# A change to a kernel

A Trainium2 kernel in raw Bass. Each change is traced through the code before it is run; then its result is given, and at the end why.

## The inputs

From the reference program:

~~~python
D_MODEL = 1024
BATCH = 1
SEQ = 512
DEPTH = 1
ATTN_WIDTH = D_MODEL // 2
ATTN_HEAD_DIM = 64
ATTN_QK_DIM = ATTN_HEAD_DIM // 2
ATTN_HEADS = ATTN_WIDTH // ATTN_HEAD_DIM
POOL_WIDTH = D_MODEL // 4
POOL_WINDOWS = (2, 4, 8, 16)
POOL_GROUPS = len(POOL_WINDOWS)
POOL_GROUP_DIM = POOL_WIDTH // POOL_GROUPS
CONV_WIDTH = D_MODEL // 4
CONV_GROUPS = 4
CONV_K = 3
MIX_WIDTH = ATTN_WIDTH + POOL_WIDTH + CONV_WIDTH
IN_WIDTH = 3 * ATTN_WIDTH + POOL_WIDTH + 3 * CONV_WIDTH
D_FF = ((8 * D_MODEL // 3 + 255) // 256) * 256
Q_BLOCK = 128
EPS = 1e-6
N_MEM = 256
BLOCK = 128
FOX_HEADS = 8
FOX_HD = 64
SWA_HEADS = 8
SWA_KV_HEADS = 2
SWA_HD = 64
WINDOW = 128
MEM_HEADS = 4
MEM_HD = 128
N_BRANCH = 3
PEER_HEADS = 8
N_KEYS = 128
N_EXPERTS = N_KEYS * N_KEYS
PEER_QD = 256
PEER_TOPK = 16
PEER_CHUNK = 128
NEG_INF = -1e30
FOX_W = FOX_HEADS * FOX_HD
SWA_W = SWA_HEADS * SWA_HD
SWA_KV_W = SWA_KV_HEADS * SWA_HD
MEM_W = MEM_HEADS * MEM_HD
_drawn_inputs = setup_inputs
def setup_inputs(seed=0):
    out = dict(first_inputs(seed))
    for name, value in second_inputs(seed + 1).items():
        if name != "x":
            out[name + "_2"] = value
    return out
def setup_inputs(seed=0):
    import zlib
    import numpy as np
    out = dict(_drawn_inputs(seed))
    spreads = {}
    factors = {'lambda_q1': 8.0,
     'lambda_k1': 8.0,
     'lambda_q2': 5.238,
     'lambda_k2': 8.0,
     'norm1_g_2': 5.862,
     'b_gate_2': 8.0,
     'fox_q_g_2': 8.0,
     'fox_k_g_2': 8.0,
     'swa_q_g_2': 8.0,
     'swa_k_g_2': 8.0,
     'swa_sinks_2': 37.2,
     'mem_norm_g_2': 8.0,
     'mem_q_g_2': 8.0,
     'mem_k_g_2': 8.0,
     'norm2_g_2': 40.035}
    for name, (base, spread) in spreads.items():
        noise = np.random.default_rng([zlib.crc32(name.encode()), seed]).standard_normal(out[name].shape)
        drawn = base * np.exp(spread * noise) if base else spread * noise
        out[name] = jnp.asarray(drawn.astype(out[name].dtype))
    for name, factor in factors.items():
        out[name] = (out[name] * factor).astype(out[name].dtype)
    return out
~~~

## The kernel

This version passes the check below. Parts that the changes do not touch are left out, as marked.

~~~python
from contextlib import ExitStack
import concourse.bass as bass
from concourse import mybir
P = 128
T = 512
QT = T // P
D = 1024
KD = D // P
DFF = 2816
FT = DFF // P
FFN_GROUPS = (8, 8, 6)
# ... lines 12 to 17 stand in the diff
TOPK = 16
CANDS = TOPK + 7 * 8 + 8
EPS = 1e-6
NEG_INF = -1e30
LAMBDA_INIT = 0.2
SLAB = 2048
PARTS = 4
PART = SLAB // PARTS
N_ADA = 6 * D // 256
ADA_FIRST = 8
ADA_LATER_AT = 10
# ... lines 29 to 38 left out
U_AT = HEADS + U_PICKS
# ... lines 40 to 59 left out
N_COLS = 0
# ... lines 61 to 72 left out
class Taken:
# ... lines 74 to 76 left out
    def take(self, sem, k=1):
        self.count[sem.name] = self.count.get(sem.name, 0) + k
        self.eng.wait_ge(sem, self.count[sem.name])
def build(nc, x_in, stream, cols_in, tables_in, mem_in, keys_in, u_rows, v_rows, out):
    g_dram = nc.dram_tensor("gates_dram", [GB, P, KEYS, GT], F32, kind="Internal").ap()
    gelu_dram = nc.dram_tensor("gelu_dram", [PAIRS, P, 2, TD], F32, kind="Internal").ap()
    with ExitStack() as ctx:
        def sb(name, shape, dt=F32):
            return ctx.enter_context(nc.sbuf_tensor(name, shape, dt))
        def sem(name):
            return ctx.enter_context(nc.semaphore(name))
        X = sb("X", [P, KD, T])
        with nc.sbuf_tensor("A_plain", [P, KD, T], F32) as A_plain:
            pass
        A_hi = sb("A_hi", [P, KD, T], F32R)
        with nc.sbuf_tensor("A_lo_plain", [P, KD, T], F32) as A_lo_plain:
            pass
        A_lo = sb("A_lo", [P, KD, T], F32R)
        with nc.sbuf_tensor("B_plain", [P, KD, T], F32) as B_plain:
            pass
        B_hi = sb("B_hi", [P, KD, T], F32R)
        with nc.sbuf_tensor("B_lo_plain", [P, KD, T], F32) as B_lo_plain:
            pass
        B_lo = sb("B_lo", [P, KD, T], F32R)
        raw = sb("raw", [P, 2, SLAB])
        with nc.sbuf_tensor("W_plain", [P, 4, SLAB], F32) as W_plain:
# ... lines 103 to 105 left out
        tab = sb("tab", [P, 512])
        ident_r = sb("ident_r", [P, P], F32R)
        col = sb("col", [P, N_COLS])
        wf_hi = sb("wf_hi", [P, KD, HEADS], F32R)
# ... lines 110 to 119 stand in the diff
            size = 1
            for n in shape:
                size *= n
            v = arena[:, start:start + size]
            if len(shape) == 2:
                v = v.rearrange("p (a b) -> p a b", b=shape[1])
            if len(shape) == 3:
                v = v.rearrange("p (a b c) -> p a b c", b=shape[1], c=shape[2])
            return v
        ident, mean_all, mean_64, mean_128 = (tab[:, i * P:(i + 1) * P] for i in range(4))
        def c_(name, i=0, n=1):
            a = COL_AT[name][0] + i
            return col[:, a:a + n]
        S = [at(512 * i, 512) for i in range(8)]
        Qt, Kt = at(4096, 4, T), at(6144, 4, T)
        V = at(8192, QT, 512)
        Ot = at(10240, 4, T)
# ... lines 137 to 141 left out
        c_row = at(15396, 1024)
# ... lines 143 to 185 left out
        v_first = (N_ADA + N_MID + PAIRS) % 2
        v_hi = [W_hi[:, v_first, :], W_hi[:, 1 - v_first, :], *(B_hi[:, 4 * i:4 * i + 4, :].rearrange("p a b -> p (a b)")
                                                                for i in range(2))]
        v_lo = [W_lo[:, v_first, :], W_lo[:, 1 - v_first, :], *(B_lo[:, 4 * i:4 * i + 4, :].rearrange("p a b -> p (a b)")
# ... lines 190 to 196 stand in the diff
        slab_half, v_half = sem("slab_half"), sem("v_half")
        slab_split = sem("slab_split")
        slab_used = sem("slab_used")
        const_loaded, table_loaded = sem("const_loaded"), sem("table_loaded")
        lin_ready = [sem(f"lin_ready{i}") for i in range(4)]
        lin_free = [sem(f"lin_free{i}") for i in range(4)]
        work_ready = [sem(f"work_ready{i}") for i in range(2)]
        work_free = [sem(f"work_free{i}") for i in range(2)]
# ... lines 205 to 207 left out
        act_step, dve_step = sem("act_step"), sem("dve_step")
        lo_ready = sem("lo_ready")
        gate_ready = sem("gate_ready")
        c_loaded, c_ready = sem("c_loaded"), sem("c_ready")
        square_ready = sem("square_ready")
# ... lines 213 to 218 stand in the diff
        hi_ready = sem("hi_ready")
        exp_ready = sem("exp_ready")
        p_ready = sem("p_ready")
        values_used = sem("values_used")
        diff_ready = sem("diff_ready")
        small_ready, small_done = sem("small_ready"), sem("small_done")
# ... lines 225 to 239 left out
        NORMS = {
# ... lines 241 to 247 left out
        HEAD_NORMS = {
# ... lines 249 to 281 left out
        def p_place(kind, u, p, turn0):
            return S[2 + u % 2] if kind == "diff" and p == 0 else bank[6 + (turn0 + u) % 2][:, :]
        L_SLOTS = {_kind: [S[0], S[1]] for _kind in BRANCHES}
        L_SLOTS["diff"] = [S[0], S[1], at(12288, 512), at(12800, 512)]
        recip_counts = at(512 * 6, 1024)
# ... lines 287 to 308 stand in the diff
                load_slab(ADA_FIRST + s, s % 2)
            for s in range(ADA_FIRST, N_ADA + 2):
# ... lines 311 to 317 stand in the diff
                for j in range(2):
                    sp.wait_ge(slab_split, s + (j - 1 - N_ADA))
                    sp.dma_start(raw[:, j, :], stream[s + j, :, :]).then_inc(slab_loaded[j], 16)
            for s in range(base - tail, base):
                sp.wait_ge(slab_split, s - 1 - N_ADA)
                sp.dma_start(raw[:, s % 2, :], stream[s, :, :]).then_inc(slab_loaded[s % 2], 16)
            def value_slab(s, j):
                slot = (base + j) % 2
                sp.wait_ge(slab_split, s + (j + base - N_ADA - 1))
                sp.dma_start(raw[:, slot, :], stream[s + (base + j), :, :]).then_inc(slab_loaded[slot], 16)
            def two_pairs(s, d):
                if s + d:
                    if s:
                        sp.wait_ge(act_ready, s + 2 * d - 2)
                else:
                    for j in range(2):
                        sp.wait_ge(g_stored[j], 8 * STORES * GB)
                for j in range(2):
                    sp.wait_ge(gelu_stored[j], s * 8 + (16 * d + 16))
# ... lines 337 to 351 left out
            for n, q in enumerate((QT - 1, *range(QT - 1))):
                sp.wait_ge(x_done, 2 * n + 2)
                sp.dma_start(out[P * q:P * q + P, :], y_tok[:, q, :]).then_inc(stored, 16)
            sp.wait_ge(stored, 16 * QT)
        @block.gpsimd
        def _(pool):
            def low_of(s):
                pool.tensor_tensor(W_lo[:, s % 2, :], raw[:, s % 2, :], W_hi[:, s % 2, :].bitcast(F32), ALU.subtract)\
# ... lines 360 to 371 stand in the diff
                def high(part):
                    cols = slice(PART * part, PART * part + PART)
                    pool.tensor_copy(W_hi[:, j, cols], raw[:, j, cols]).then_inc(slab_half, 1)
                def low(part):
                    cols = slice(PART * part, PART * part + PART)
                    pool.wait_ge(slab_half, s * PARTS + (PARTS * j + part + 1))
                    return pool.tensor_tensor(W_lo[:, j, cols], raw[:, j, cols], W_hi[:, j, cols].bitcast(F32),
                                              ALU.subtract)
                pool.tensor_tensor(beat[:, :], zero[:, :], zero[:, :], ALU.add)
                high(0)
                for part in range(1, PARTS):
                    high(part)
                    low(part - 1)
                low(PARTS - 1).then_inc(slab_split, 1)
            pool.memset(zero[:, :], 0.0).then_inc(zero_ready, 1)
            pool.wait_ge(zero_ready, 1)
# ... lines 388 to 397 stand in the diff
                for j in range(2):
                    split(s, j)
# ... lines 400 to 429 left out
        def _(pe):
            take = Taken(pe).take
            at_ = {"slab": 0, "lin": 0, "work": 0, "turn": 0, "values": 0}
            ready_in = [0, 0, 0, 0]
            mm = pe.matmul
# ... lines 435 to 448 left out
                tile_signal.append((slab_used, at_["slab"]))
                last.then_inc(slab_used, 1)
            def work():
                n = at_["work"]
                at_["work"] += 1
                if n >= 2:
                    pe.wait_ge(work_free[n % 2], n // 2)
                return n % 2
# ... lines 457 to 462 left out
            def slab():
# ... lines 464 to 479 left out
            def features_on_partitions(which, n_slabs, kts=KD, n=T, beside=iter(())):
                for _ in range(n_slabs):
                    slot = slab()
                    for m in range(2):
                        b = lin()
                        last = product(bank[b][:, 0:n], [(w_tile(slot, 256 * k + P * m), act_tile(which, k, 0, n))
# ... lines 486 to 496 stand in the diff
                        lh, ll = w_tile(slots[i // per_slab], stride * k + P * (i % per_slab))
                        rh, rl = act_tile(which, k)
                        mm(bank[b][:, :], lh, rh, start=k == ks[0], stop=False, skip_group_check=True)
                        mm(bank[b][:, :], lh, rl, start=False, stop=False, skip_group_check=True)
                        last = mm(bank[b][:, :], ll, rh, start=False, stop=k == ks[-1], skip_group_check=True)
                        if k == ks[-1]:
                            if i % per_slab < per_slab - 1:
                                lin_done(last, b)
                            else:
                                tile_signal.append((slab_used, at_["slab"] - n_slabs + 1 + i // per_slab))
                                last.then_inc(slab_used, 1)
            def tokens_on_partitions(which, n_slabs, blocks, first=0, width=256, beside=iter(())):
                for _ in range(n_slabs):
                    if width == 256:
                        slot = slab()
                    else:
                        slot = (N_ADA + at_["slab"] - 1) % 2
                    for q in range(blocks):
                        b = lin()
                        last = product(bank[b][:, 0:width], [(act_tile(which, k, P * q, P),
# ... lines 517 to 531 stand in the diff
                    b = work()
                    mm(bank[4 + b][:, 0:n], mean, S[g % 2][:, 0:n], start=True, stop=True).then_inc(work_ready[b], 1)
                g = 0
                for name in names:
                    tiles, n, mean, _ = HEAD_NORMS[name]
                    for _ in tiles:
                        yield mean_of(g, mean, n)
                        g += 1
            def attention(kind):
# ... lines 541 to 545 left out
                def scores(u):
                    h, q = us[u]
                    if kind == "fox" and q == 0:
                        b = work()
                        mm(bank[4 + b][:, :], ident[0:HEADS, h:h + 1].to_broadcast([HEADS, P]), c_heads,
                           start=True, stop=True, skip_group_check=True).then_inc(work_ready[b], 1)
                    for p in range(a["parts"]):
                        b = work()
                        w = P * (a["k1"](q) - a["k0"](q))
                        if kind == "diff":
                            rows = slice(64 * (h % 2) + 32 * p, 64 * (h % 2) + 32 * p + 32)
                            queries, keys_ = act_tile("B", h // 2, P * q, P), act_tile("A", h // 2)
                            product(bank[4 + b][:, :], [([x[rows, :] for x in queries], [x[rows, :] for x in keys_])])\
                                .then_inc(work_ready[b], 1)
                            continue
                        last = mm(bank[4 + b][:, 0:w], a["q"](h, p)[:, P * q:P * q + P],
                                  a["k"](h, p)[:, P * a["k0"](q):P * a["k1"](q)], start=True, stop=kind != "fox",
                                  skip_group_check=True)
                        if kind == "fox":
                            last = mm(bank[4 + b][:, w - P:w], ident, causal, start=False, stop=True,
                                      skip_group_check=True)
                        last.then_inc(work_ready[b], 1)
# ... lines 568 to 615 left out
                for u in range(len(us) + 3):
# ... lines 617 to 620 left out
                    if 2 <= u <= len(us) + 1:
                        turns(u - 2)
                    if u >= 3:
# ... lines 624 to 629 stand in the diff
            features_on_partitions("A", 4)
            pe.wait_ge(diff_ready, 1)
            for g in range(2):
                b = work()
                for r in range(2):
                    last = mm(bank[4 + b][64 * r:64 * r + 64, :], c_("w_pool", 64 * g, 64)[64 * r:64 * r + 64, :],
                              S[g][64 * r:64 * r + 64, :], start=True, stop=True, skip_group_check=True)
                last.then_inc(work_ready[b], 1)
            tokens_on_partitions("A", 2, QT)
# ... lines 639 to 647 stand in the diff
            stage()
            for n, g in enumerate(FFN_GROUPS):
                if n == 0:
                    behind_split("A")
# ... lines 652 to 663 left out
            for br in BRANCHES:
# ... lines 665 to 673 left out
                elif br == "swa":
                    beside = head_norm("swa_q", "swa_k")
                    features_on_partitions("A", 1, beside=beside)
                    slot = slab()
                    b = lin()
                    lin_done(product(bank[b][:, :], [(w_tile(slot, 256 * k), act_tile("A", k))
                                                     for k in range(KD)]), b)
# ... lines 681 to 688 stand in the diff
                    tokens_on_partitions("B", 2, MEM // P, beside=beside)
                stage()
                attention(br)
                behind_split("B", ks=range(4), n_slabs=1, stride=512)
# ... lines 693 to 697 left out
                    last = product(bank[b][:, :], [(w_tile(slot, 512 * k + P * m), act_tile("B", k))
                                                   for k in range(4)])
# ... lines 700 to 761 left out
            first = U_AT
# ... lines 763 to 783 left out
            for q in (QT - 1, *range(QT - 1)):
                for m in range(KD):
                    last = mm(two_banks[q][:, P * m:P * m + P], X[:, m, P * q:P * q + P], ident, start=m % 4 == 0, stop=False,
                              skip_group_check=True)
# ... lines 788 to 817 left out
        def _(act):
            take = Taken(act).take
            at_ = {"tile": 0, "work": 0, "turn": 0, "values": 0, "probs": 0}
            own = [0]
            def step(ins):
                own[0] += 1
                ins.then_inc(act_step, 1)
                act.wait_ge(act_step, own[0])
            def stage_end():
                act.drain().then_inc(act_stage, 1)
                take(dve_stage)
# ... lines 829 to 844 left out
            def root(n, to):
                w = at_["work"]
                at_["work"] += 1
                act.wait_ge(work_ready[w % 2], w // 2 + 1)
                act.activation(to[:, 0:n], bank[4 + w % 2][:, 0:n], ACT.Sqrt, bias=small[:, 0:1])\
                    .then_inc(work_free[w % 2], 1)
            def squares(name, ready=None):
                src, n, _, _, _ = NORMS[name]
                step(act.activation(small[:, 40:41], small[:, 0:1], ACT.Sqrt))
                for k in range(KD):
                    if ready:
                        ready(k)
                    if k >= 4:
                        take(square_summed)
                    act.activation(S[k % 4][:, 0:n], src[:, k, :], ACT.Square).then_inc(norm_square, 1)
# ... lines 860 to 863 left out
            def norm(name):
                src, n, _, shift, to = NORMS[name]
# ... lines 866 to 872 stand in the diff
                        take(whole_ready)
                        act.activation(A_hi[:, k, :], bank[6 + k % 2][:, :], ACT.Identity, bias=shift(k))\
                            .then_inc(hi_ready, 1)
                elif to:
                    split(KD, lambda k: bank[6 + k % 2][:, 0:n], to, n=n)
            def split(tiles, source, to, first=0, n=T):
                for k in range(tiles):
                    take(whole_ready)
                    act.activation((A_hi if to == "A" else B_hi)[:, first + k, 0:n], source(k), ACT.Copy)\
                        .then_inc(hi_ready, 1)
            def head_norm(*names, copied=()):
                tiles = [(t, HEAD_NORMS[name][1]) for name in names for t in HEAD_NORMS[name][0]]
                for i in range(len(tiles) + 1):
                    if i < len(tiles):
                        t, n = tiles[i]
                        if copied:
                            act.wait_ge(lin_free[copied[i] % 4], copied[i] // 4 + 1)
                        act.activation(S[i % 2][:, 0:n], t, ACT.Square).then_inc(square_ready, 1)
                    if i >= 1:
                        if i >= 3:
                            take(normed)
                        root(tiles[i - 1][1], S[2 + (i - 1) % 2])
                    if i == len(tiles):
                        for _ in range(min(2, len(tiles))):
                            take(normed)
                    yield
            def attention(kind):
# ... lines 900 to 906 left out
                for u in range(len(us) + 3):
                    if u < len(us):
                        h, q = us[u]
                        w = P * (a["k1"](q) - a["k0"](q))
                        for p in range(a["parts"]):
                            n = w0 + u * a["parts"] + p + (h + 1 if kind == "fox" else 0)
                            act.wait_ge(work_free[n % 2], n // 2 + 1)
# ... lines 914 to 916 left out
                            if kind == "swa":
                                act.activation(small[:, 32 + i % 4:33 + i % 4], c_("sinks", h), ACT.Exp,
                                               bias=small[:, 24 + i % 2:25 + i % 2])
                            places = len(L_SLOTS[kind])
                            act.activation(p_place(kind, u, p, turn0)[:, 0:w], L_SLOTS[kind][i % places][:, 0:w],
                                           ACT.Exp, scale=-1.0, bias=small[:, 24 + i % places:25 + i % places],
                                           accum_out=small[:, 28 + i % 4:29 + i % 4]).then_inc(exp_ready, 1)
# ... lines 924 to 940 left out
                    if kind == "diff" and u % 2 and u < len(us):
                        modulation(ADA_FIRST + u // 2)
                at_["values"] += len(us)
# ... lines 944 to 974 stand in the diff
                copy_to(pool_in[:, i, 8:8 + T])
            for i in range(2):
# ... lines 977 to 989 left out
            for c in range(2):
                for q in range(QT):
                    copy_to(V[:, q, 256 * c:256 * c + 256], width=256)
                if c == 0:
# ... lines 994 to 1006 stand in the diff
            stage_end()
            norm("ffn")
            stage_end()
            for g in FFN_GROUPS:
                for i in range(g):
# ... lines 1012 to 1014 left out
                    act.activation(B_hi[:, i, :], S[2 + i % 2], ACT.Copy).then_inc(hi_ready, 1)
# ... lines 1016 to 1027 left out
            for n_br, br in enumerate(BRANCHES):
# ... lines 1029 to 1042 left out
                if br == "fox":
# ... lines 1044 to 1046 left out
                    act.activation(forget_ln, forget_exp, ACT.Ln, bias=small[0:HEADS, 1:2]).then_inc(small_done, 1)
# ... lines 1048 to 1144 left out
            act.drain().then_inc(g_copied, 8)
# ... lines 1146 to 1152 left out
            first = U_AT
            for q, (with_tokens, between) in enumerate(U_BLOCKS):
# ... lines 1155 to 1171 left out
                for s in range(between):
                    for part in range(STORES // 2 * s, STORES // 2 * (s + 1) if s < 2 else 0):
                        store_gates(q, part)
                    gelus(first + with_tokens + s)
                first += with_tokens + between
            act.wait_ge(u_dotted, SLOTS)
# ... lines 1178 to 1184 stand in the diff
            def operand(p):
                act.wait_ge(act_ready, p + 1)
                if p >= 4:
# ... lines 1188 to 1205 left out
        def _(dve):
            take = Taken(dve).take
            at_ = {"tile": 0, "work": 0, "turn": 0, "exp": 0, "normed": 0}
            own = [0]
            def step(ins):
                own[0] += 1
                ins.then_inc(dve_step, 1)
                dve.wait_ge(dve_step, own[0])
            def stage_end():
                dve.drain().then_inc(dve_stage, 1)
                take(act_stage)
# ... lines 1217 to 1223 left out
            def work():
                w = at_["work"]
                at_["work"] += 1
                dve.wait_ge(work_ready[w % 2], w // 2 + 1)
                return w % 2, w // 2 + 1
            def root_inverse(n, to):
                w = at_["work"]
                at_["work"] += 1
                dve.wait_ge(work_free[w % 2], w // 2 + 1)
                step(dve.reciprocal(to[:, 0:n], to[:, 0:n]))
            def rest(k, source, to, first, n=T, followed=True):
                take(hi_ready)
                hi, lo = (A_hi, A_lo) if to == "A" else (B_hi, B_lo)
                ins = dve.tensor_tensor(lo[:, first + k, 0:n], source, hi[:, first + k, 0:n].bitcast(F32), ALU.subtract)
                if followed:
                    ins.then_inc(lo_ready, 1)
                    take(lo_ready)
                else:
                    step(ins)
            def norm(name, before=None):
                src, n, gain, shift, to = NORMS[name]
                w = at_["work"]
                at_["work"] += 1
# ... lines 1247 to 1255 stand in the diff
                                                 op0=ALU.mult, op1=ALU.mult).then_inc(whole_ready, 1)
                    elif k < KD:
                        dve.scalar_tensor_tensor(out=src[:, k, :], in0=src[:, k, :], scalar=gain(k), in1=root,
                                                 op0=ALU.mult, op1=ALU.mult).then_inc(x_normed, 1)
                    if to and k >= 1:
                        y = bank[6 + (k - 1) % 2][:, 0:n]
                        take(hi_ready)
                        if shift:
                            ins = dve.scalar_tensor_tensor(out=lo[:, k - 1, 0:n], in0=y, scalar=shift(k - 1),
                                                           in1=hi[:, k - 1, 0:n].bitcast(F32),
                                                           op0=ALU.add, op1=ALU.subtract)
                        else:
                            ins = dve.tensor_tensor(lo[:, k - 1, 0:n], y, hi[:, k - 1, 0:n].bitcast(F32), ALU.subtract)
                        if name == "mem":
                            step(ins)
                        else:
                            ins.then_inc(lo_ready, 1)
                            take(lo_ready)
                dve.drain().then_inc(work_free[w % 2], 1)
            def split(tiles, source, to, first=0, followed=True):
                for k in range(tiles):
                    rest(k, source(k), to, first, followed=followed)
            def head_norm(*names):
                tiles = [(t, HEAD_NORMS[name][1], HEAD_NORMS[name][3](i))
                         for name in names for i, t in enumerate(HEAD_NORMS[name][0])]
                for i, (t, n, gain) in enumerate(tiles):
                    r = S[2 + i % 2]
                    root_inverse(n, r)
                    dve.scalar_tensor_tensor(out=t, in0=t, scalar=gain, in1=r[:, 0:n], op0=ALU.mult, op1=ALU.mult)\
                        .then_inc(normed, 1)
                at_["normed"] += len(tiles)
                dve.wait_ge(normed, at_["normed"])
            def attention(kind):
# ... lines 1289 to 1292 left out
                def logits(u):
# ... lines 1294 to 1296 left out
                    if q == 0 and kind == "fox":
                        b, n = work()
                        dve.tensor_copy(ck[:, h % 2, :], bank[4 + b][:, :]).then_inc(work_free[b], 1)
# ... lines 1300 to 1303 left out
                    for p in range(a["parts"]):
# ... lines 1305 to 1311 left out
                        first, times = 3.0e38, -1.0
                        if kind == "diff":
                            bias, times = dist[:, 384 - P * q:384 - P * q + T], 2.0 ** -(h + 1)
                        elif kind == "fox":
                            bias, times = ck[:, h % 2, 0:w], 1.0
                        elif kind == "swa":
                            bias, first = swa_bias[:, h % 2, 256 - w:256], small[:, 48 + h:49 + h]
                        else:
                            bias = zero[:, :].to_broadcast([P, w])
                        dve.tensor_tensor_reduce(L, bias, s, times, first, ALU.add, ALU.min, top)\
                            .then_inc(work_free[b], 1)
                        i += 1
                def normalise(u):
# ... lines 1325 to 1332 left out
                    sums = small[:, 28 + j % 4:28 + j % 4 + parts]
# ... lines 1334 to 1338 left out
                    if kind == "diff":
                        p1 = p_place(kind, u, 1, n0)
                        step(dve.tensor_scalar(p1, p1, inv[:, 1:2], small[:, 6:7], ALU.mult, ALU.mult))
                        dve.scalar_tensor_tensor(out=S[4 + u % 2], in0=p0, scalar=inv[:, 0:1], in1=p1,
                                                 op0=ALU.mult, op1=ALU.add).then_inc(p_ready, 1)
                    else:
                        dve.tensor_scalar(S[4 + u % 2][:, 0:w], p0[:, 0:w], inv, None, ALU.mult).then_inc(p_ready, 1)
# ... lines 1346 to 1353 left out
            step(dve.memset(small[:, :], 0.0))
            dve.memset(small[:, 0:1], EPS)
            dve.memset(small[:, 1:2], 1.0)
# ... lines 1357 to 1372 stand in the diff
                step(dve.tensor_tensor(S[5][:, 32 * i:32 * i + 32], lam[:, 64 * i:64 * i + 32],
                                       lam[:, 64 * i + 32:64 * i + 64], ALU.mult))
            dve.tensor_reduce(small[:, 2:4], S[5][:, 0:64].rearrange("p (i n) -> p i n", i=2), AX, ALU.add)\
                .then_inc(small_ready, 1)
            dve.tensor_scalar(small[:, 8:12], c_("g_subln", 0, 4), 1.0 - LAMBDA_INIT, None, ALU.mult)
            dve.tensor_scalar(small[:, 16:17], c_("g_fox_q"), -(HD ** -0.5), None, ALU.mult)
# ... lines 1379 to 1403 stand in the diff
                dve.memset(conv_in[:, i, 0:1], 0.0)
                dve.memset(conv_in[:, i, 1 + T:2 + T], 0.0)
# ... lines 1406 to 1414 left out
            step(dve.drain())
            for i in range(2):
# ... lines 1417 to 1423 left out
                dve.tensor_tensor(y, y, b_gate_t[:, i, :], ALU.mult).then_inc(whole_ready, 1)
# ... lines 1425 to 1439 left out
            dve.drain().then_inc(diff_ready, 1)
            for g in range(2):
                b, n = work()
                dve.tensor_scalar(S[2 + g], bank[4 + b][:, :], c_("pool_scale", g), None, ALU.mult)\
                    .then_inc(work_free[b], 1)
                dve.wait_ge(work_free[b], n)
# ... lines 1446 to 1451 stand in the diff
            n = 2 * ADA_FIRST
# ... lines 1453 to 1462 stand in the diff
                    if gate is None:
                        tile(lambda b: dve.tensor_tensor(X[:, m, :], b[:, :], X[:, m, :], ALU.add))
                    else:
# ... lines 1466 to 1472 left out
            for g in FFN_GROUPS:
                for i in range(g):
# ... lines 1475 to 1479 left out
                    dve.drain().then_inc(whole_ready, 1)
# ... lines 1481 to 1488 left out
            for br in BRANCHES:
                skip(4)
                if br == "fox":
# ... lines 1492 to 1494 left out
                    dve.scalar_tensor_tensor(out=forget_abs, in0=forget, scalar=-1.0, in1=forget,
                                             op0=ALU.mult, op1=ALU.min).then_inc(small_ready, 1)
# ... lines 1497 to 1552 left out
            for h in range(HEADS):
                skip(2)
                for q in range(QT):
                    b, n = work()
                    c = cand[:, q % 2, :]
                    first, second = (top_v[:, q, h, TOPK * i:TOPK * i + TOPK] for i in range(2))
# ... lines 1559 to 1690 left out
    slabs = []
    def columns(w, first=0, last=None):
        for a in range(first, w.shape[1] if last is None else last, 256):
            slabs.append(_slab(w[:, a:a + 256]))
    ada = i["w_ada"][0].T.reshape(N_ADA, 2, P, D).transpose(0, 2, 1, 3).reshape(N_ADA, P, SLAB)
# ... lines 1696 to 1747 left out
        "b_ada": tiles(i["b_ada"]), "g_mix": tiles(i["g_mix"]), "g_subln": tiles(i["g_subln"]),
# ... lines 1749 to 1795 left out
~~~

## The check

Each version is built for the chip and then run in the instruction-level simulator with its race detector on. The run must end, and the outputs must be finite and agree with the reference within bounds. A version can fail by a data race, a semaphore race, a deadlock, NaN or inf, wrong values, a read of memory that it has not written, or a refusal by the build. The simulator fills memory that was never written with NaN and refuses most reads of bytes that still belong to an earlier tile.

## Change 1, to the kernel above

~~~diff
--- before.py
+++ after.py
@@ -12,6 +12,7 @@
 HEADS = 8
 HD = 64
 BUSY = 3
+HEAD_BUSY = 4
 MEM = 256
 MEM_HEADS = 4
 KEYS = 128
@@ -110,10 +111,11 @@
         wf_lo = sb("wf_lo", [P, KD, HEADS], F32R)
         mod = sb("mod", [P, 48])
         gs = sb("gs", [P, 2, KD])
-        small = sb("small", [P, 56])
+        small = sb("small", [P, 88])
         zero = sb("zero", [P, 1])
         beat = sb("beat", [P, 1])
         arena = sb("arena", [P, ARENA])
+        roots = small[:, 56:88]
         two_banks = [ctx.enter_context(nc.psum_tensor(f"banks{2 * i}", [P, 1024], F32)) for i in range(4)]
         bank = [two_banks[i // 2][:, 512 * (i % 2):512 * (i % 2) + 512] for i in range(8)]
         def at(start, *shape):
@@ -190,7 +192,7 @@
                                                                 for i in range(2))]
         y_tok = X.rearrange("p (q a) b -> p q (a b)", q=QT)
         slab_loaded = [sem("slab_loaded0"), sem("slab_loaded1")]
-        ada_loaded = [sem(f"ada_loaded{i}") for i in range(4)]
+        ada_loaded = [sem(f"ada_loaded{i}") for i in range(ADA_FIRST)]
         ada_used = sem("ada_used")
         ada_times_c = sem("ada_times_c")
         zero_ready = sem("zero_ready")
@@ -213,6 +215,7 @@
         norm_square = sem("norm_square")
         square_summed = sem("square_summed")
         root_ready = sem("root_ready")
+        root_inverted, root_spread = sem("root_inverted"), sem("root_spread")
         x_normed = sem("x_normed")
         normed = sem("normed")
         whole_ready = sem("whole_ready")
@@ -287,22 +290,23 @@
         def ada_rows(slab):
             return slab.rearrange("p (m i) -> p m i", m=2)
         c_rows = c_row.unsqueeze(1).to_broadcast([P, 2, D])
-        def ada_place(s):
-            return W_plain[:, s - 2, :] if 2 <= s < 6 else raw[:, s % 2, :]
+        ada_places = [at(4096 + SLAB * i, SLAB) for i in range(4)] + \
+            [t[:, 4 * i:4 * i + 4, :].rearrange("p a b -> p (a b)") for t in (B_plain, B_lo_plain) for i in range(2)]
+        c_psum = two_banks[0][:, :]
         tile_signal = []
+        def head_root(b, i):
+            return bank[(6, 7, 5 - b, 4 + b)[i]]
         @block.sync
         def _(sp):
             base = N_ADA + N_MID + PAIRS
             sp.dma_start(c_row, cols_in[:, N_COLS:N_COLS + D]).then_inc(c_loaded, 16)
-            for s in range(2):
-                sp.dma_start(raw[:, s, :], stream[s, :, :]).then_inc(slab_loaded[s], 16)
-            sp.dma_start(X[:, :, :], x_in.rearrange("(k p) t -> p k t", p=P)).then_inc(const_loaded, 16)
-            for s in range(4):
-                sp.dma_start(W_plain[:, s, :], stream[2 + s, :, :]).then_inc(ada_loaded[s], 16)
+            for s in range(ADA_FIRST):
+                sp.dma_start(ada_places[s], stream[s, :, :]).then_inc(ada_loaded[s], 16)
+                if s == 0:
+                    sp.dma_start(X[:, :, :], x_in.rearrange("(k p) t -> p k t", p=P)).then_inc(const_loaded, 16)
             def load_slab(n, place):
                 sp.dma_start(raw[:, place, :], stream[n, :, :]).then_inc(slab_loaded[place], 16)
-            for s in range(6, ADA_FIRST + 2):
-                sp.wait_ge(ada_used, s - 5 if s < ADA_FIRST else s - 1)
+            for s in range(ADA_FIRST, ADA_FIRST + 2):
                 load_slab(s, s % 2)
             for s in range(2, ADA_LATER_AT):
                 sp.wait_ge(slab_split, s - 1)
@@ -311,7 +315,7 @@
                 if s < ADA_FIRST + 2:
                     sp.wait_ge(slab_split, ADA_LATER_AT - 1 + s - ADA_FIRST)
                 else:
-                    sp.wait_ge(ada_used, s - 1)
+                    sp.wait_ge(ada_used, s - 1 - ADA_FIRST)
                 load_slab(ADA_LATER_AT + s, s % 2)
             tail = (base - N_ADA) % 2
             with sp.Fori(N_ADA + ADA_LATER_AT + 2, base - tail - 1, 2) as s:
@@ -360,12 +364,12 @@
                     .then_inc(slab_split, 1)
             def split_whole(s):
                 j = s % 2
-                pool.wait_ge(slab_loaded[j], (s - j) * 8 + (8 * (N_ADA - 4) + 16))
+                pool.wait_ge(slab_loaded[j], (s - j) * 8 + (8 * (N_ADA - ADA_FIRST) + 16))
                 pool.wait_ge(slab_used, s - 1)
                 pool.tensor_copy(W_hi[:, j, :], raw[:, j, :]).then_inc(slab_half, 1)
                 pool.wait_ge(slab_half, s + (IN_PARTS * (PARTS - 1) + 1))
                 low_of(s)
-            def split(s, j, ada=N_ADA - 4):
+            def split(s, j, ada=N_ADA - ADA_FIRST):
                 pool.wait_ge(slab_loaded[j], s * 8 + (8 * ada + 16))
                 if not isinstance(s, int) or s >= 2:
                     pool.wait_ge(slab_used, s + (j - 1))
@@ -388,10 +392,10 @@
             n = N_MID + 2 * PAIRS
             for s in range(0, ADA_LATER_AT, 2):
                 for j in range(2):
-                    split(s, j, ADA_FIRST - 4)
+                    split(s, j, 0)
             pool.wait_ge(c_ready, 2)
             for s in range(ADA_FIRST, N_ADA):
-                pool.wait_ge(slab_loaded[s % 2], 8 * (s - s % 2 + ADA_LATER_AT - 4) + 16)
+                pool.wait_ge(slab_loaded[s % 2], 8 * (s - s % 2 + ADA_LATER_AT - ADA_FIRST) + 16)
                 w = ada_rows(raw[:, s % 2, :])
                 pool.tensor_tensor(w, w, c_rows, ALU.mult).then_inc(ada_times_c, 1)
             with pool.Fori(ADA_LATER_AT, IN_PARTS - 1, 2) as s:
@@ -486,11 +490,13 @@
                                                          for k in range(kts)])
                         lin_done(last, b) if m == 0 else slab_done(last)
                         next(beside, None)
-            def behind_split(which, ks=range(KD), waits=range(KD), n_slabs=1, stride=256):
+            def behind_split(which, ks=range(KD), waits=range(KD), n_slabs=1, stride=256, ahead=None):
                 slots = [slab() for _ in range(n_slabs)]
                 per_slab = stride // P
                 banks = [lin() for _ in range(n_slabs * per_slab)]
                 for k in ks:
+                    if ahead and k == waits[0]:
+                        ahead()
                     if k in waits:
                         take(lo_ready)
                     for i, b in enumerate(banks):
@@ -517,15 +523,26 @@
                                                               w_tile(slot, 256 * k + first, width)) for k in range(KD)])
                         lin_done(last, b) if q < blocks - 1 else slab_done(last)
                         next(beside, None)
-            def norm(name):
-                n = NORMS[name][1]
+            def norm_sums(name):
+                blocks = NORMS[name][1] // P
                 b = work()
                 for k in range(KD):
                     take(norm_square)
-                    last = mm(bank[4 + b][:, 0:n], mean_all, S[k % 4][:, 0:n], start=k == 0, stop=k == KD - 1)
+                    for q in range(blocks):
+                        last = mm(bank[4 + b][:, q:q + 1], S[k % 4][:, P * q:P * q + P], mean_all[:, 0:1],
+                                  start=k == 0 and q == 0, stop=k == KD - 1, skip_group_check=True)
                     if k < 4:
                         last.then_inc(square_summed, 1)
                 last.then_inc(work_ready[b], 1)
+                return b, blocks
+            def norm_spread(b, blocks):
+                take(root_inverted)
+                for q in range(blocks):
+                    last = mm(bank[4 + b][:, P * q:P * q + P], roots[:, q:q + 1].to_broadcast([P, P]), ident,
+                              start=q == 0, stop=True, skip_group_check=True)
+                last.then_inc(root_spread, 1)
+            def norm(name):
+                norm_spread(*norm_sums(name))
             def head_norm(*names):
                 def mean_of(g, mean, n):
                     take(square_ready)
@@ -624,6 +641,8 @@
                         values(u - 3)
             take(const_loaded, 16 * 3)
             norm("first")
+            for _ in range(HEAD_BUSY):
+                mm(bank[2][:, :], mean_all, tab[:, :], start=True, stop=True, skip_group_check=True)
             behind_split("A")
             stage()
             features_on_partitions("A", 3)
@@ -639,9 +658,24 @@
             stage()
             attention("diff")
             stage()
-            for _ in head_norm("subln"):
-                pass
-            behind_split("B", ks=(4, 5, 6, 7, 0, 1, 2, 3), waits=range(4))
+            b = work()
+            for i in range(4):
+                take(square_ready)
+                for q in range(QT):
+                    last = mm(bank[4 + b][:, 8 * i + 2 * q:8 * i + 2 * q + 2], S[i][:, P * q:P * q + P], mean_64[:, 0:P:HD],
+                              start=i == 0 and q == 0, stop=True, skip_group_check=True)
+            last.then_inc(work_ready[b], 1)
+            def spread_heads():
+                take(root_inverted)
+                for i in range(4):
+                    for q in range(QT):
+                        for r in range(2):
+                            at_head = 8 * i + 2 * q + r
+                            last = mm(head_root(b, i)[HD * r:HD * r + HD, P * q:P * q + P],
+                                      roots[:, at_head:at_head + 1].to_broadcast([P, HD]), ident,
+                                      start=q == 0, stop=True, skip_group_check=True)
+                    last.then_inc(root_spread, 1)
+            behind_split("B", ks=(4, 5, 6, 7, 0, 1, 2, 3), waits=range(4), ahead=spread_heads)
             stage()
             features_on_partitions("B", 3)
             norm("ffn")
@@ -681,8 +715,9 @@
                     next(beside)
                     tokens_on_partitions("A", 1, QT, first=P, width=P, beside=beside)
                 else:
-                    norm("mem")
+                    sums = norm_sums("mem")
                     features_on_partitions("A", 1)
+                    norm_spread(*sums)
                     stage()
                     beside = head_norm("mem_q", "mem_k")
                     features_on_partitions("B", 2, n=MEM, beside=beside)
@@ -866,7 +901,7 @@
                 w = at_["work"]
                 at_["work"] += 1
                 act.wait_ge(work_ready[w % 2], w // 2 + 1)
-                act.activation(bank[4 + w % 2][:, 0:n], bank[4 + w % 2][:, 0:n], ACT.Sqrt, bias=small[:, 0:1])\
+                act.activation(roots[:, 0:n // P], bank[4 + w % 2][:, 0:n // P], ACT.Sqrt, bias=small[:, 0:1])\
                     .then_inc(root_ready, 1)
                 if to and shift:
                     for k in range(KD):
@@ -944,31 +979,26 @@
                 at_["probs"] += len(us)
                 at_["work"] += len(us) * a["parts"] + (HEADS if kind == "fox" else 0)
             def modulation(s):
-                act.wait_ge(ada_times_c, s + 1)
+                act.wait_ge(ada_times_c, s + 1 - ADA_FIRST)
                 for m in range(2):
-                    w = (ada_place(s) if s < ADA_FIRST else raw[:, s % 2, :])[:, D * m:D * m + D]
+                    w = raw[:, s % 2, D * m:D * m + D]
                     ins = act.activation(w, w, ACT.Copy, accum_out=mod[:, 2 * s + m:2 * s + m + 1])
                 ins.then_inc(ada_used, 1)
             def silu_of_c(n):
                 if n > 1:
                     act.dma_start(c_row, cols_in[:, N_COLS:N_COLS + D]).then_inc(c_loaded, 16)
                 act.wait_ge(c_loaded, 16 * n)
-                act.activation(c_row, c_row, ACT.Silu).then_inc(c_ready, 1)
+                act.activation(c_psum if n == 1 else c_row, c_row, ACT.Silu).then_inc(c_ready, 1)
             act.dma_start(col[:, :], cols_in[:, 0:N_COLS]).then_inc(const_loaded, 16)
             act.dma_start(tab[:, :], tables_in[:, 0:512]).then_inc(const_loaded, 16)
             silu_of_c(1)
-            for s in range(2):
-                modulation(s)
             act.wait_ge(const_loaded, 16 * 3)
             take(small_ready)
-            act.activation(small[:, 4:6], small[:, 2:4], ACT.Exp).then_inc(small_done, 1)
+            squares("first")
+            norm("first")
+            stage_end()
             act.activation(wf_hi[:, :, :], c_("w_forget", 0, 64).rearrange("p (k h) -> p k h", k=KD), ACT.Copy)\
                 .then_inc(small_done, 1)
-            squares("first")
-            for s in range(2, ADA_FIRST):
-                modulation(s)
-            norm("first")
-            stage_end()
             load(dist, "distance")
             load(recip_counts, "pool_recip")
             for i in range(2):
@@ -994,13 +1024,18 @@
                     split(2, lambda i: S[2 + i], "B", first=4)
             for i in range(4):
                 act.activation(A_hi[:, i, :], Kt[:, i, :], ACT.Copy).then_inc(hi_ready, 1)
+            act.activation(small[:, 4:6], small[:, 2:4], ACT.Exp).then_inc(small_done, 1)
             loaded()
             stage_end()
             silu_of_c(2)
             attention("diff")
             stage_end()
-            for _ in head_norm("subln"):
-                pass
+            for i in range(4):
+                act.activation(S[i], Ot[:, i, :], ACT.Square).then_inc(square_ready, 1)
+            w = at_["work"]
+            at_["work"] += 1
+            act.wait_ge(work_ready[w % 2], w // 2 + 1)
+            act.activation(roots, bank[4 + w % 2][:, 0:32], ACT.Sqrt, bias=small[:, 0:1]).then_inc(root_ready, 1)
             split(4, lambda i: Ot[:, i, :], "B")
             stage_end()
             squares("ffn", after_residual())
@@ -1178,7 +1213,7 @@
             act.activation(dots, dots, ACT.Gelu).then_inc(dots_gelu, 1)
             def high(p):
                 slab = p + N_MID + PAIRS
-                act.wait_ge(slab_loaded[slab % 2], 8 * (slab - slab % 2 + N_ADA - 4) + 16)
+                act.wait_ge(slab_loaded[slab % 2], 8 * (slab - slab % 2 + N_ADA - ADA_FIRST) + 16)
                 if p >= 4:
                     act.wait_ge(slab_used, slab - 3)
                 act.activation(v_hi[p % 4], raw[:, slab % 2, :], ACT.Copy).then_inc(v_half, 1)
@@ -1247,9 +1282,10 @@
                 root = bank[4 + w % 2][:, 0:n]
                 hi, lo = (A_hi, A_lo) if to == "A" else (B_hi, B_lo)
                 take(root_ready)
-                step(dve.reciprocal(root, root))
+                dve.reciprocal(roots[:, 0:n // P], roots[:, 0:n // P]).then_inc(root_inverted, 1)
                 if before:
                     before()
+                take(root_spread)
                 for k in range(KD + 1):
                     if k < KD and to:
                         dve.scalar_tensor_tensor(out=bank[6 + k % 2][:, 0:n], in0=src[:, k, :], scalar=gain(k), in1=root,
@@ -1357,16 +1393,15 @@
             for h in range(HEADS):
                 rows = slice(64 * (h % 2), 64 * (h % 2) + 64)
                 dve.memset(small[rows, 12 + h // 2:13 + h // 2], -(2.0 ** (h + 1)) * 32 ** -0.5)
-            def ada_product(s):
-                if 2 <= s < 6:
-                    dve.wait_ge(ada_loaded[s - 2], 16)
-                else:
-                    dve.wait_ge(slab_loaded[s % 2], 16 if s < 2 else 32)
-                w = ada_rows(ada_place(s))
-                dve.tensor_tensor(w, w, c_rows, ALU.mult).then_inc(ada_times_c, 1)
+            def first_modulations(*slabs):
+                for s in slabs:
+                    dve.wait_ge(ada_loaded[s], 16)
+                    for m in range(2):
+                        w = ada_places[s][:, D * m:D * m + D]
+                        dve.scalar_tensor_tensor(out=w, in0=w, scalar=1.0, in1=c_psum, op0=ALU.mult, op1=ALU.mult,
+                                                 accum_out=mod[:, 2 * s + m:2 * s + m + 1])
             dve.wait_ge(c_ready, 1)
-            for s in range(2):
-                ada_product(s)
+            first_modulations(0)
             take(const_loaded, 16 * 3)
             lam = c_("lambda", 0, 128)
             for i in range(2):
@@ -1379,25 +1414,26 @@
             dve.tensor_scalar(small[:, 48:56], c_("sinks", 0, 8), -1.0, None, ALU.mult)
             dve.tensor_scalar(small[:, 17:18], c_("g_swa_q"), HD ** -0.5, None, ALU.mult)
             dve.tensor_scalar(small[:, 18:19], c_("g_mem_q"), P ** -0.5, None, ALU.mult)
-            take(small_done, 2)
-            step(dve.tensor_tensor(small[:, 7:8], small[:, 5:6], small[:, 4:5], ALU.subtract))
-            dve.tensor_scalar(small[:, 6:7], small[:, 7:8], -LAMBDA_INIT, None, ALU.add)
+            biases = bank[3][:, 0:56]
+            dve.tensor_copy(biases, col[:, 0:56])
             dve.tensor_copy(ident_r[:, :], ident)
-            dve.tensor_tensor(wf_lo[:, :, :], c_("w_forget", 0, 64).rearrange("p (k h) -> p k h", k=KD),
-                              wf_hi[:, :, :].bitcast(F32), ALU.subtract)
             def gain(i, g):
                 a = 8 + 24 * i
                 return dve.scalar_tensor_tensor(out=gs[:, i, :], in0=mod[:, a:a + 8], scalar=1.0, in1=c_(g, 0, 8),
                                                 op0=ALU.add, op1=ALU.mult)
-            for s in range(2, ADA_FIRST):
-                ada_product(s)
+            first_modulations(*range(1, ADA_FIRST - 1))
             def first_modulation():
-                take(ada_used, ADA_FIRST)
+                first_modulations(ADA_FIRST - 1)
+                step(dve.drain())
                 n = 2 * ADA_FIRST
-                step(dve.tensor_tensor(mod[:, 0:n], mod[:, 0:n], c_("b_ada", 0, n), ALU.add))
-                step(gain(0, "g_mix"))
+                step(dve.tensor_tensor(mod[:, 0:n], mod[:, 0:n], biases[:, 0:n], ALU.add))
+                step(dve.scalar_tensor_tensor(out=gs[:, 0, :], in0=mod[:, 8:16], scalar=1.0, in1=biases[:, 48:56],
+                                              op0=ALU.add, op1=ALU.mult))
             norm("first", first_modulation)
             stage_end()
+            take(small_done)
+            dve.tensor_tensor(wf_lo[:, :, :], c_("w_forget", 0, 64).rearrange("p (k h) -> p k h", k=KD),
+                              wf_hi[:, :, :].bitcast(F32), ALU.subtract)
             for i in range(2):
                 dve.memset(pool_in[:, i, 0:8], 0.0)
                 dve.memset(pool_in[:, i, 8 + T:16 + T], 0.0)
@@ -1446,6 +1482,9 @@
                 dve.drain().then_inc(whole_ready, 1)
             split(2, lambda i: S[2 + i], "B", first=4, followed=False)
             split(4, lambda i: Kt[:, i, :], "A", followed=False)
+            take(small_done)
+            step(dve.tensor_tensor(small[:, 7:8], small[:, 5:6], small[:, 4:5], ALU.subtract))
+            dve.tensor_scalar(small[:, 6:7], small[:, 7:8], -LAMBDA_INIT, None, ALU.add)
             stage_end()
             attention("diff")
             take(ada_used, N_ADA - ADA_FIRST)
@@ -1453,10 +1492,19 @@
             step(dve.tensor_tensor(mod[:, n:48], mod[:, n:48], c_("b_ada", n, 48 - n), ALU.add))
             gain(1, "g_ffn")
             stage_end()
-            head_norm("subln")
-            for i in range(4):
-                dve.drain().then_inc(whole_ready, 1)
-            split(4, lambda i: Ot[:, i, :], "B")
+            w = at_["work"]
+            at_["work"] += 1
+            take(root_ready)
+            dve.reciprocal(roots, roots).then_inc(root_inverted, 1)
+            for i in range(5):
+                if i < 4:
+                    take(root_spread)
+                    o = Ot[:, i, :]
+                    dve.scalar_tensor_tensor(out=o, in0=o, scalar=small[:, 8 + i:9 + i], in1=head_root(w % 2, i)[:, :],
+                                             op0=ALU.mult, op1=ALU.mult).then_inc(whole_ready, 1)
+                if i >= 1:
+                    rest(i - 1, Ot[:, i - 1, :], "B", 0)
+            dve.drain().then_inc(work_free[w % 2], 1)
             stage_end()
             def residual(gate=None):
                 for m in range(KD):
~~~

### Trace

1. The hunks, in order.
 - `HEAD_BUSY = 4`. `small` grows from 56 to 88 columns (128 bytes), with `roots = small[:, 56:88]`.
 - `ada_loaded` becomes 8 semaphores; `root_inverted` and `root_spread` are new.
 - `ada_places` (arena 4096 to 12288, B_hi and B_lo bytes), `c_psum` (banks 0 and 1), `head_root` (banks 6, 7, 5-b, 4+b).
 - SP sends slabs 0 to 7 to `ada_places`; `raw` starts at slab 8. The `slab_loaded`, `ada_used` and `ada_times_c` constants shift.
 - PE: norm splits into sums and spread; busy matmuls use bank 2; subln is rewritten; the mem norm is spread after its features.
 - ACT: Sqrt into `roots`; modulation drops to slabs 8 and up; `wf_hi` and Exp move; subln squares go into S[0..3].
 - DVE: `first_modulations` with `accum_out`, `biases` in bank 3, `wf_lo` and lambda moved, a new subln loop.

2. Slab counts. `ADA_FIRST = 8`, `N_ADA = 24`, `ADA_LATER_AT = 10`. Slabs 8 and 9 are now the first on `raw`, and `split(0, j, 0)` waits for 16: first load of each place. `split(2, j, 0)` waits for 32: second. For ada slab 8, gpsimd waits for 8*(8+10-8)+16 = 96, the sixth load of place 0 after five mixed slabs. In the later loop, s=10 gives 80+128+16 = 224 = 14 loads: 5 mixed, 8 ada, then this one. `split_whole` and `high` take the same shift of 4 slabs. The printed counts agree.

3. Ada counts. `modulation(8)` waits `ada_times_c` for 1, the first gpsimd increment. SP for s=10 waits `ada_used` for 1, meaning slab 8 left place 0; for s=25 it waits for 16, meaning slab 23. DVE `take(ada_used, N_ADA - ADA_FIRST)` now starts from zero and asks for 16, all that ACT gives. Closed.

4. Do the new ada places collide? The arena part is columns 4096 to 12287. S[0..3] is 0 to 2047, S[5] starts at 2560 and `c_row` at 15396, so none overlap. B_hi and B_lo are untouched by `norm("first")`, which writes A. ACT's `load(dist, ...)` and the DVE memsets of `pool_in` come after `stage_end()`, whose drain follows every `first_modulations`. Each slab has its own semaphore, so no two DMAs share a count.

5. PSUM in the head. ACT writes banks 0 and 1 through `activation(c_psum ...).then_inc(c_ready, 1)`; DVE waits `c_ready` for 1. Could `behind_split("A")` overwrite them while `first_modulations(7)` still reads? Its first matmul follows `take(lo_ready)` at k=0, and DVE raises `lo_ready` only inside the norm loop, after `before()`. Busy matmuls touch bank 2 alone. Bank 3 (`biases`) is next written after `stage()`. Each DVE instruction has one PSUM input: `c_psum`, or `biases` beside `mod`. So the one-PSUM-input limit on VectorE, stated by the Trainium skill's PSUM page, holds.

6. Are the `mod` sums right and settled? Each half of a slab has 1024 columns, multiplied by `c_psum` and summed into `mod[:, 2s+m]`. `step(dve.drain())` precedes the reads of `mod` and `biases`. Columns 0:48 are taken as `b_ada` and 48:56 as `g_mix`; the host dictionary lists them in that order, but the `COL_AT` lines are left out. `gs` reads `mod[:, 8:16]`, the old `gain(0)` slice. Whether `accum_out` on `scalar_tensor_tensor` adds is not shown; the Trainium skill does not say, so some risk stays.

7. Norm arithmetic. The sums use S block as stationary and `mean_all[:, 0:1]` as moving: out[token, q] is the mean square. Is one `start` enough for four columns? The PSUM page says `first_mm` clears the whole bank's bits on written quadrants, then clear bits overwrite. At k=0, q=0 the bank is cleared, q=1..3 overwrite, and k=1..7 add. Correct. ACT reads exactly n/128 columns, all written. The spread computes roots[n] on every partition, because the broadcast stationary against `ident` selects row n.

8. Norm ordering. PE `work_ready` goes to ACT Sqrt, `root_ready` to DVE reciprocal, `root_inverted` to PE spread, `root_spread` to the DVE loop. PE overwrites bank 4+b only after ACT has read it through that chain. The next Sqrt into `roots` follows a later `work_ready` on PE, behind the spread that read `roots`; the Trainium skill's TensorE page states matmuls complete in program order. The initial `memset(small)` is followed by a `step` and precedes `small_ready`, which ACT takes.

9. Mem: could `features_on_partitions("A", 1)` between sums and spread deadlock with DVE, which sits at `take(root_spread)`? It calls `lin()` twice. There are four lin banks, so these two need only tiles produced before this norm to be free. No later evacuation is needed to reach `norm_spread`. The exact order of earlier DVE and ACT evacuations is left out, so this closes on what is printed only as likely.

10. Subln sums. ACT squares four Ot tiles into S[0..3]; PE takes `square_ready` four times. `mean_64[:, 0:P:HD]` is columns 0 and 64, giving two head means per token in columns 8i+2q and +1, up to 31. ACT reads 32 columns. Only i=0, q=0 has `start`; the rest hit clear bits and overwrite.

11. Subln spread. For i, q, r the output is rows 64r..64r+63, columns 128q.., from column 8i+2q+r: matches the sums. `start=q == 0` is raised for r=0 and r=1 separately, clearing quadrants 0-1 and 2-3. K=128 with M=64 at start partition 0 or 64 is an allowed column tile position.

12. Are the four target banks free? Banks 6 and 7 and the other work bank 5-b served `attention("diff")`, whose consumers drain at `stage_end` before PE passes `stage()` (its body is left out). Bank 4+b is last read by Sqrt, before `root_inverted`. Afterwards `norm("ffn")` uses 5-b, after another `stage()`. DVE derives b from its own work counter: one slot on each engine, as on PE and ACT. One `work_free` increment closes that slot, so later waits stay in step.

13. The DVE subln loop: STT on tile i raises `whole_ready`; ACT `split` takes it, writes B_hi, raises `hi_ready`; DVE `rest(i-1)` takes that and raises `lo_ready`. At i=0 nothing waits on ACT; at i=4 only `rest(3)` runs. PE reaches `ahead()` after k=4..7, and needs no `lo_ready` before then, so no cycle arises. `normed` loses four on both sides: DVE dropped its increments and ACT its takes.

14. `small_done`: `wf_hi` gives 1, Exp gives 2, both from ACT in order. DVE takes 1 for `wf_lo` and 2 before lambda; `small[:, 2:4]` survives until Exp. Lambda is followed by a drain before attention. `c_row` is reloaded after stage barriers, after the first Silu read it. Closed.

15. Nothing found breaks an order, a count or a bank. The riskiest new access is the borrowed banks 5-b, 6 and 7, written without a `work_free` wait; `stage()` after `attention("diff")` closes it. What remains is `accum_out` on the DVE op and the unseen column order. The forecast is a pass.

Verdict before the run: it passes the check (chance of passing: 80 in 100).

### Result

The version passed the check. It also gave the right result on a Trainium2 chip.

## Why change 1 passed

A near version failed with a data race:

~~~text
RaceCondition: Single-core race (core 0)
READ(small) without proper synchronization with prior op WRITE(small) which is DVE instruction #1, but this READ is only synchronized with DVE instructions through #0.
Prior Instruction I-14895 : DVE Memset out=[dt.float32@small_set:[[88, 128], [1, 88]]] mode=Const constant=0  update:S[dve_step]++1
Current Instruction I-11994 : ACT Activation wait:S[const_loaded]>=48 out=[dt.float32@small_set+40:[[88, 128], [1, 1]]] in=[dt.float32@small_set:[[88, 128], [1, 1]], 0, 1, 0] func=ActivationFunctionType.Sqrt  update:S[act_step]++1
~~~

From that version to this one:

~~~diff
--- before.py
+++ after.py
@@ -994,4 +994,5 @@
             silu_of_c(1)
             act.wait_ge(const_loaded, 16 * 3)
+            take(small_ready)
             squares("first")
             norm("first")
@@ -1024,5 +1025,4 @@
             for i in range(4):
                 act.activation(A_hi[:, i, :], Kt[:, i, :], ACT.Copy).then_inc(hi_ready, 1)
-            take(small_ready)
             act.activation(small[:, 4:6], small[:, 2:4], ACT.Exp).then_inc(small_done, 1)
             loaded()
~~~

The change is easiest to break where ACT first reads `small`. ACT used to run `modulation` on two slabs and take `small_ready` before `squares("first")`. The change removes those modulations and moves the Exp of `small[:, 2:4]`, the direct consumer of that semaphore, far later.

`squares` opens with `ACT.Sqrt` on `small[:, 0:1]`, and `norm` uses the same column as the Sqrt bias. DVE writes it with `step(dve.memset(small[:, :], 0.0))` and then `dve.memset(small[:, 0:1], EPS)`. The wait `act.wait_ge(const_loaded, 16 * 3)` covers only DMAs.

This version keeps `take(small_ready)` before `squares("first")`. DVE raises that semaphore on the `tensor_reduce` into `small[:, 2:4]`, after both memsets, with waited `step` calls between.

The near version left the take beside the Exp. Its message shows the result: ACT's Sqrt I-11994, holding only `wait:S[const_loaded]>=48`, reads `small` while the memset I-14895 is unordered with it; ACT is synchronized only through DVE instruction #0.

The rule comes from the message and the code: a wait must stand before the first dependent read. The Trainium skill's overview agrees that engines synchronize only through semaphores.

The trace in hindsight. The forecast was right. Step 8 decided it: the memset is followed by a step and "precedes `small_ready`, which ACT takes". It did not spell out that the take must stand before `squares("first")`, and step 15 ranked the borrowed banks as riskier. Recounted: 96 is six loads, 224 is fourteen, and `ada_used` reaches 16 for slabs 8 to 23.

Step 6 (`COL_AT` order and `accum_out`), step 9 (earlier evacuations) and step 12 (the body of `stage()`) rested on left-out lines or, for `accum_out`, on behaviour that the printed code does not show. The pass settles these for the simulator, and the chip's right result supports them there.

To carry over. When a wait's original consumer moves later in an engine's stream, check every read left behind that the wait also ordered, here the EPS column that the Sqrt reads, and that the wait still stands before the first of them.
